# A change to a kernel

A Trainium2 kernel in raw Bass. Each change is traced through the code before it is run; then its result is given, and at the end why.

## The inputs

From the reference program:

~~~python
D_MODEL = 1024
BATCH = 1
SEQ = 512
DEPTH = 1
BLOCK = 128
EPS = 1e-6
MLA_HEADS = 8
MLA_NOPE = 64
MLA_ROPE = 32
MLA_V = 64
MLA_KV_RANK = 256
ROPE_THETA = 10000.0
DIL_PATTERNS = ((128, 1), (512, 4), (2048, 16))
N_DIL_GROUPS = 3
DIL_HEADS = 8
DIL_HEAD_DIM = 64
N_EXPERT_GROUPS = 4
EXPERTS_PER_GROUP = 8
N_EXPERTS = N_EXPERT_GROUPS * EXPERTS_PER_GROUP
TOP_K_EXPERT = 2
D_FF_EXPERT = 256
MLA_Q_COLS = MLA_HEADS * (MLA_NOPE + MLA_ROPE)
DIL_COLS = 3 * N_DIL_GROUPS * DIL_HEADS * DIL_HEAD_DIM
GATE_COLS = 2 * D_MODEL
IN_COLS = MLA_Q_COLS + MLA_KV_RANK + MLA_ROPE + DIL_COLS + GATE_COLS
DEPTH_2 = 2
HEAD_DIM = 64
MOBA_HEADS = 8
SB_HEADS = 8
MOBA_WIDTH = MOBA_HEADS * HEAD_DIM
SB_WIDTH = SB_HEADS * HEAD_DIM
ATTN_IN = 3 * (MOBA_WIDTH + SB_WIDTH)
ATTN_OUT = MOBA_WIDTH + SB_WIDTH
MOBA_BLOCK = 256
MOBA_TOPK = 3
MOBA_Q_CHUNK = 32
SB_Q_BLOCK = 128
ROPE_THETA_2 = 500000.0
ROPE_DIMS = HEAD_DIM // 4
GDN_HEADS = 8
GDN_HEAD_DIM = 128
GDN_CONV = 4
def setup_inputs(seed=0):
    out = dict(first_inputs(seed))
    for name, value in second_inputs(seed + 1).items():
        if name != "x":
            out[name + "_2"] = value
    return out
def setup_inputs(seed=0):
    import zlib
    import numpy as np
    out = dict(_drawn_inputs(seed))
    spreads = {}
    factors = {'norm_attn': 4.388,
     'b_gate': 8.0,
     'norm_ckv': 5.895,
     'q_norm_mla': 8.0,
     'k_norm_mla': 8.0,
     'q_norm_dil': 8.0,
     'k_norm_dil': 5.146,
     'b_router_group': 59.16,
     'b_router_expert': 21.522,
     'norm_mix_g_2': 3.19,
     'norm_ffn_g_2': 13.592,
     'gdn_norm_g_2': 26.694,
     'norm_ffn': 5.57}
    for name, (base, spread) in spreads.items():
        noise = np.random.default_rng([zlib.crc32(name.encode()), seed]).standard_normal(out[name].shape)
        drawn = base * np.exp(spread * noise) if base else spread * noise
        out[name] = jnp.asarray(drawn.astype(out[name].dtype))
    for name, factor in factors.items():
        out[name] = (out[name] * factor).astype(out[name].dtype)
    return out
~~~

## The kernel

This version passes the check below. Parts that the changes do not touch are left out, as marked.

~~~python
from contextlib import ExitStack
import numpy as np
import concourse.bass as bass
from concourse import mybir
F32 = mybir.dt.float32
I32 = mybir.dt.int32
U32 = mybir.dt.uint32
ALU = mybir.AluOpType
ACT = mybir.ActivationFunctionType
AX = mybir.AxisListType
P = 128
S = 512
NT = S // P
D = 1024
KD = D // P
# ... lines 16 to 19 left out
GROUPS, DIL_H, HD = 3, 8, 64
DIL = (1, 4, 16)
STRIDE = S // P
N_GRP, PER_GRP = 4, 8
NE = N_GRP * PER_GRP
FF = 256
NBLK = 2 * S // P + NE - 1
H = 8
ROPE2 = HD // 4
GD = 128
CONV = 4
CHUNK = 64
# ... lines 32 to 38 left out
def constants():
    r = np.arange(P)
    part, col = r[:, None], r[None, :]
    chunk = part // CHUNK == col // CHUNK
    strip = np.zeros((P, 31), np.float32)
# ... lines 44 to 57 left out
    parts = {
# ... lines 59 to 71 left out
        "block": np.tile(np.arange(NBLK), (P, 1)),
# ... lines 73 to 94 left out
class Queue:
    def __init__(self, engine, sem):
        self.engine, self.sem, self.count, self.waited = engine, sem, 0, {}
    def after(self, *marks):
        for sem, value in marks:
            if self.waited.get(sem.name, 0) < value:
                self.engine.wait_ge(sem, value)
                self.waited[sem.name] = value
        return self
    def run(self, instruction):
        instruction.then_inc(self.sem, 1)
        self.count += 1
        return self.sem, self.count
    def last(self):
        return (self.sem, self.count) if self.count else None
class Slot:
    def __init__(self, buf):
        self.buf, self.free = buf, []
class Ring:
    def __init__(self, bufs):
        self.slots = [Slot(b) for b in bufs]
    def take(self):
        return self.slots.pop(0)
    def give(self, slot, *marks):
        slot.free = list(marks)
        self.slots.append(slot)
class Loads:
    def __init__(self, queue, bufs, sems):
        self.queue = queue
        self.ring = Ring(bufs)
        self.sems = dict(zip([id(s) for s in self.ring.slots], sems))
        self.counts = {id(s): 0 for s in self.ring.slots}
    def load(self, view, source, *marks):
        slot = self.ring.take()
        self.queue.after(*slot.free, *marks)
        self.queue.engine.dma_start(view(slot.buf), source).then_inc(self.sems[id(slot)], 16)
        self.counts[id(slot)] += 16
        slot.ready = (self.sems[id(slot)], self.counts[id(slot)])
# ... lines 133 to 143 stand in the diff
                live.append(job)
        going = {id(j): next(j, "done") != "done" for j in reversed(live)}
        live = [j for j in live if going[id(j)]]
        if background is not None:
            background()
class Core:
    def __init__(self, nc, ctx, io, at):
        self.nc, self.ctx, self.io, self.at = nc, ctx, io, at
        self.nsem = 0
        self.PE = Queue(nc.tensor, self.sem("pe_done"))
        self.ACT = Queue(nc.scalar, self.sem("act_done"))
        self.DVE = Queue(nc.vector, self.sem("dve_done"))
        self.POOL = Queue(nc.gpsimd, self.sem("pool_done"))
        self.SP = Queue(nc.sync, self.sem("sp_done"))
        self.banks = Ring([ctx.enter_context(nc.psum_tensor(f"bank{i}", [P, 512], F32)) for i in range(8)])
        nw = 7
        self.weights = Loads(self.SP, [self.sb(f"weights{i}", [P, 2048]) for i in range(nw)],
                             [self.sem(f"weights{i}_in") for i in range(nw)])
        self.scratch = Ring([self.sb(f"scratch{i}", [P, 512]) for i in range(13)])
        self.small = Ring([self.sb(f"small{i}", [P, 32]) for i in range(12)])
        self.xT = self.sb("xT", [P, KD, S])
        self.hT = self.sb("hT", [P, KD, S])
        self.arena = self.sb("arena", [P, 24 * S])
        self.mixed = self.sb("mixed", [P, KD, S])
# ... lines 168 to 170 left out
        self.h_ready = []
        self.h_free = []
        self.later = []
        self.padded = Ring([self.sb(f"padded_q{i}", [P, H, P]) for i in range(2)])
# ... lines 175 to 177 left out
        return self.ctx.enter_context(self.nc.sbuf_tensor("sb_" + name, shape, dt))
    def const(self, name, rows=P):
        a, n = self.at[name]
        if a >= self.at["dist0"][0]:
            a -= self.at["dist0"][0]
            return self.mixed[:, 0:3, :].rearrange("p a t -> p (a t)")[0:rows, a:a + n]
        return self.consts[0:rows, a:a + n]
    def barrier(self):
        marks = [q.last() for q in (self.PE, self.ACT, self.DVE, self.POOL) if q.last()]
        for q in (self.PE, self.ACT, self.DVE, self.POOL):
            q.after(*marks)
    def load_once(self, queue, dst, src, name):
        sem = self.sem(name)
        queue.engine.dma_start(dst, src).then_inc(sem, 16)
        return sem, 16
    def weight_chunk(self, w, c0, n, kt=KD, k0=0):
        src = w[k0 * P:(k0 + kt) * P, c0:c0 + n].rearrange("(k p) n -> p k n", p=P)
        slot = self.weights.load(lambda b: b[:, 0:kt * n].rearrange("p (k n) -> p k n", k=kt), src)
        slot.w = slot.buf[:, 0:kt * n].rearrange("p (k n) -> p k n", k=kt)
        return slot
    def feature_product(self, slot, m, actT, kt, marks, bank=None, first=True, last=True):
        nc, PE = self.nc, self.PE
        if bank is None:
            bank = self.banks.take()
            PE.after(*bank.free)
        PE.after(slot.ready, *marks)
        for k in range(kt):
            mm = nc.tensor.matmul(bank.buf[:], slot.w[:, k, m * P:(m + 1) * P], actT[:, k, :],
                                  start=first and k == 0, stop=last and k == kt - 1)
        return bank, PE.run(mm)
    def token_product(self, slot, n, toks, kt, marks, c0=0, bank=None, at=0):
        nc, PE = self.nc, self.PE
# ... lines 210 to 213 left out
        for k in range(kt):
            mm = nc.tensor.matmul(bank.buf[:, at:at + n], toks(k), slot.w[:, k, c0:c0 + n],
                                  start=k == 0, stop=k == kt - 1)
        return bank, PE.run(mm)
    def inv_rms_rows(self, squares, n, width):
        nc, PE, A, V = self.nc, self.PE, self.ACT, self.DVE
        bank = self.banks.take()
        PE.after(*bank.free)
        for k in range(n):
            sq, mark = squares(k)
            PE.after(mark)
            mm = PE.run(nc.tensor.matmul(bank.buf[:], self.const("ones"), sq.buf[:],
# ... lines 226 to 238 left out
        nc, V, A = self.nc, self.DVE, self.ACT
        out = self.hT if out is None else out
        inv, ready = self.inv_rms_rows(lambda k: self.square_tile(self.xT[:, k, :], self.x_ready[k]), KD, D)
        V.after(ready, *self.h_free)
        self.h_ready = []
# ... lines 244 to 251 left out
    def inv_rms_small(self, sums, width, mark, eps=True):
        nc, A, V = self.nc, self.ACT, self.DVE
# ... lines 254 to 258 left out
        nc, A, V = self.nc, self.ACT, self.DVE
# ... lines 260 to 273 left out
        nc, G = self.nc, self.POOL
# ... lines 275 to 287 left out
    def transpose_blocks(self, blocks, rows, marks):
        nc, PE = self.nc, self.PE
        bank = self.banks.take()
        PE.after(*bank.free, *marks)
        for i, b in enumerate(blocks):
            mm = nc.tensor.transpose(bank.buf[0:rows, i * P:(i + 1) * P], b, self.const("ident"))
        return bank, PE.run(mm)
    def copy(self, out, src, marks, on=None):
        self.turn = not self.turn
        if on == "act" or (on is None and self.turn):
            self.ACT.after(*marks)
            return self.ACT.run(self.nc.scalar.copy(out, src))
        self.DVE.after(*marks)
        return self.DVE.run(self.nc.vector.tensor_copy(out, src))
    turn = False
    def add_residual(self, bank, m, j, gate=None):
        nc, V = self.nc, self.DVE
# ... lines 305 to 320 left out
        nc, PE, A, V = self.nc, self.PE, self.ACT, self.DVE
        n = blocks * P
        bank = self.banks.take()
# ... lines 324 to 357 left out
        slot = self.padded.take()
# ... lines 359 to 372 left out
        nc, V, A = self.nc, self.DVE, self.ACT
# ... lines 374 to 381 left out
        for out, turn, add in ((sin, 0.0, 0.0), (cos, 0.25, TWO_PI / 4)):
# ... lines 383 to 404 left out
        nc, PE, V = self.nc, self.PE, self.DVE
# ... lines 406 to 441 left out
def setup(c):
# ... lines 443 to 450 left out
    c.col = {name: c.cols[:, i:i + n] for name, (i, n) in COLS.items()}
    c.ada_b = c.col["ada_b"].rearrange("p (l j) -> p l j", l=2)
    c.conv_w = c.col["conv"].rearrange("p (t j) -> p t j", t=CONV)
    nrow = sum(n for _, n in ROWS.values())
    c.rows = c.sb("rows", [P, nrow])
    c.row = {name: c.rows[:, i:i + n] for name, (i, n) in ROWS.items()}
    c.pos = c.sb("pos", [P, 2 * NT], I32)
    sem = c.sem("parameters_in")
    for dst, src in ((c.cols[:], io["cols"]), (c.rows[:], io["rows"].partition_broadcast(P)), (c.pos[:], io["positions"])):
        nc.gpsimd.dma_start(dst, src).then_inc(sem, 16)
# ... lines 461 to 468 left out
    for slot in c.padded.slots:
        slot.free = [c.POOL.run(nc.gpsimd.memset(slot.buf[:], 0.0))]
# ... lines 471 to 490 left out
    nc, PE, A, V, G = c.nc, c.PE, c.ACT, c.DVE, c.POOL
    w_in = c.io["w_in"]
# ... lines 493 to 497 left out
    free = []
    for g in range(GROUPS):
        ready = []
# ... lines 501 to 506 left out
        def tile(i, slot, half, dst, part, g, ready, free):
            heads = DIL_H // 2
            bank, m = c.token_product(slot, 256, fold(c, g, i), KD, c.h_ready)
            if i == NT - 1:
                c.weights.give(slot, m)
            yield
            if part == 2:
                m = c.copy(v[:, i, half * 256:(half + 1) * 256], bank.buf[:, 0:256], [m, *free])
                c.banks.give(bank, m)
                ready.append(m)
                return
            n = c.scratch.take()
            V.after(*n.free)
            src = bank.buf[:, 0:256].rearrange("p (h d) -> p h d", h=heads)
            m = c.head_norm(src, heads, HD, n.buf[:, 0:256].rearrange("p (h d) -> p h d", h=heads), [m])
            c.banks.give(bank, m)
            yield
            yield
            tb, m = c.transpose_blocks([n.buf[:, j * P:(j + 1) * P] for j in range(2)], P, [m])
            c.scratch.give(n, m)
            gain = columns(c.col["qdil" if part == 0 else "kdil"], g)
            A.after(m, *free)
            m = A.run(nc.scalar.activation(dst[:, 2 * half:2 * half + 2, i * P:(i + 1) * P],
                                           tb.buf[:, 0:256].rearrange("p (a t) -> p a t", a=2),
                                           ACT.Identity, scale=gain))
            c.banks.give(tb, m)
            ready.append(m)
        pipelined(projections(), 4, c.idle)
        last = []
# ... lines 536 to 541 left out
        def head(g, i, lo, h, t, ready, last):
            blocks = i - lo + 1
            dist = c.const(f"dist{g}")
            bias = [(c.const("slope")[:, h * P:(h + 1) * P], dist[:, (2 - blocks) * P:] if g == 0 else dist, 0)]
            def query():
                if h == 0:
                    t["q"], t["q_in"] = c.pad_queries(q, slice(i * P, (i + 1) * P), ready)
                return t["q"].buf[:, h, :], t["q_in"]
            def out():
                if h == 0:
                    t["out"] = c.head_pair_banks()
                if h == DIL_H - 1:
                    c.padded.give(t["q"], c.PE.last())
                return c.pair_columns(t["out"], h)
            def done(m):
                if h < DIL_H - 1:
                    return
                for r in range(2):
                    mc = c.copy(c.kept(outs[g][:, i, :], r), c.kept(t["out"][r].buf[:], r), [m])
                    c.banks.give(t["out"][r], mc)
                    last.append(mc)
                last.append(m)
                yield
            return c.softmax_job(query, k[:, h // 2, lo * P:(i + 1) * P], blocks, bias, 1.0,
                                 lambda b: v[:, lo + b, (h // 2) * P:(h // 2 + 1) * P], out,
                                 negmax[:, g, i, h:h + 1], den[:, g, i, h:h + 1], ready, done)
        pipelined(heads_of(), 6, c.idle)
        free = last
# ... lines 570 to 576 left out
                mm = nc.tensor.transpose(bank.buf[0:DIL_H, i * P:(i + 1) * P], src[:, g, i, :], c.const("ident"))
# ... lines 578 to 604 left out
    bank = c.banks.take()
# ... lines 606 to 609 left out
            mm = nc.tensor.matmul(bank.buf[:, at:at + DIL_H], t8[:, g, folded(g, i)], c.const("ident", DIL_H)[:, 0:DIL_H],
                                  start=True, stop=True)
# ... lines 612 to 614 left out
    ready = c.copy(coef.buf[:, 0:ncf], bank.buf[:, 0:ncf], [m, *coef.free], "dve")
# ... lines 616 to 624 left out
        tb, m = c.transpose_blocks([outs[g][:, i, j * P:(j + 1) * P] for j in range(4)], P, [m])
# ... lines 626 to 635 left out
    pipelined((spread(g, i) for g in range(GROUPS) for i in range(NT)), 3)
# ... lines 637 to 639 left out
    nc, PE, A, V, G = c.nc, c.PE, c.ACT, c.DVE, c.POOL
    w_in, w_ukv = c.io["w_in"], c.io["w_ukv"]
# ... lines 642 to 645 left out
    ready = []
# ... lines 647 to 655 left out
        tb, m = c.transpose_blocks([n.buf[:, j * MLA_D:(j + 1) * MLA_D] for j in range(heads)], MLA_D, [m])
# ... lines 657 to 664 left out
        bank, m = c.token_product(slot, wq, fold(c, 0, i), KD, c.h_ready)
# ... lines 666 to 675 left out
        for part in range(MLA_H // heads_q):
# ... lines 677 to 680 left out
    slot = c.weight_chunk(w_in, C_CKV, KV_RANK)
    slot2 = c.weight_chunk(w_in, C_CKV + KV_RANK, ROPE)
    def ckv(i):
        bank, m = c.token_product(slot, KV_RANK, fold(c, 0, i), KD, c.h_ready)
        bank, m = c.token_product(slot2, ROPE, fold(c, 0, i), KD, c.h_ready, bank=bank, at=KV_RANK)
        slot.used = m
# ... lines 687 to 693 left out
        tb, m = c.transpose_blocks([n.buf[:, j * P:(j + 1) * P] for j in range(2)], P, [m])
# ... lines 695 to 702 left out
    pipelined((ckv(i) for i in range(NT)), 3, c.idle)
    c.weights.give(slot, slot.used)
    c.weights.give(slot2, slot.used)
    slot = c.weight_chunk(w_ukv, 0, MLA_H * (NOPE + MLA_V), kt=KV_RANK // P)
    def kvtile(i, half):
        heads = 4
        bank, m = c.token_product(slot, 512, lambda kk: ckvT[:, kk, i * P:(i + 1) * P], 2, ckv_ready, c0=512 * half)
        slot.used = m
# ... lines 711 to 723 left out
    pipelined((kvtile(i, half) for half in range(2) for i in range(NT)), 5, c.idle)
# ... lines 725 to 727 left out
    nc, PE, V = c.nc, c.PE, c.DVE
    def head(i, h, t):
        def query():
            if not pairs:
                return q[0:MLA_D, h, i * P:(i + 1) * P], []
            if h == 0:
                t["q"], t["q_in"] = c.pad_queries(q, slice(i * P, (i + 1) * P), ready)
            return t["q"].buf[:, h, :], t["q_in"]
        def out():
            if h == 0:
                t["out"] = c.head_pair_banks()
            if pairs and h == H - 1:
                c.padded.give(t["q"], c.PE.last())
            return c.pair_columns(t["out"], h)
        def done(m):
            if h < H - 1:
                return
            sums, o = t["sums"], c.scratch.take()
            V.after(m, *o.free)
            mr = V.run(nc.vector.reciprocal(sums.buf[:, 0:H], sums.buf[:, 0:H]))
            V.after(mr)
            for r in range(2):
                mo = V.run(nc.vector.tensor_tensor(
                    c.kept(o.buf[:], r), c.kept(t["out"][r].buf[:], r),
                    sums.buf[:, r:H:2].unsqueeze(2).to_broadcast([P, H // 2, HD]), ALU.mult))
                c.banks.give(t["out"][r], mo)
            c.small.give(sums, mo)
            c.small.give(t["negmax"], mo)
            yield
            tb, mt = c.transpose_blocks([o.buf[:, j * P:(j + 1) * P] for j in range(4)], P, [mo])
            c.scratch.give(o, mt)
            mt = c.copy(c.mixed[:, out0:out0 + 4, i * P:(i + 1) * P],
                        tb.buf[:].rearrange("p (a t) -> p a t", a=4), [mt])
            c.banks.give(tb, mt)
            c.mixed_ready.append(mt)
        if h == 0:
            t["sums"], t["negmax"] = c.small.take(), c.small.take()
            V.after(*t["negmax"].free)
            c.ACT.after(*t["sums"].free)
        return (yield from c.softmax_job(
            query, keys(h)[:, 0:(i + 1) * P], i + 1, [(c.const("ident"), c.const("causal"), i * P)], scale,
            lambda b: v[:, b, (h // 2) * P:(h // 2 + 1) * P], out,
            t["negmax"].buf[:, h:h + 1], t["sums"].buf[:, h:h + 1], ready, done))
# ... lines 771 to 777 left out
    nc, PE, A, V = c.nc, c.PE, c.ACT, c.DVE
    merged = c.arena[:, 0:KD * S].rearrange("p (a t) -> p a t", a=KD)
    c.barrier()
    ready = []
# ... lines 782 to 784 left out
        def column(m_, jj=jj, gates=gates, projs=projs):
# ... lines 786 to 808 left out
        pipelined((column(m_) for m_ in range(2)), 2, c.idle)
# ... lines 810 to 813 left out
def project_out(c, w, actT, kt, ready, gate=None):
    per = 16 // 2
    for jj in range(KD // 2):
        banks = [None, None]
# ... lines 818 to 824 left out
        for m_ in range(2):
            j = 2 * jj + m_
            c.add_residual(banks[m_], m, j, None if gate is None else gate(j))
def moe(c):
    nc, io, PE, A, V, G = c.nc, c.io, c.PE, c.ACT, c.DVE, c.POOL
# ... lines 830 to 832 left out
    def take(n, dt=None):
        a = L[:, at[0]:at[0] + n]
        at[0] += n
        return a if dt is None else a.bitcast(dt)
    NL = N_GRP + NE
# ... lines 838 to 872 left out
    bank = c.banks.take()
    PE.after(*bank.free)
    for i in range(NT):
        c.token_product(wg, N_GRP, fold(c, 0, i), KD, c.h_ready, bank=bank, at=i * NL)
        _, m = c.token_product(we, NE, fold(c, 0, i), KD, c.h_ready, bank=bank, at=i * NL + N_GRP)
# ... lines 878 to 944 left out
            mm = nc.tensor.matmul(rank.buf[:, i * NE:(i + 1) * NE], c.const("before" if j == i else "ones"),
                                  both[:, j, :], start=j == 0, stop=j == i)
# ... lines 947 to 988 left out
    G.after((tsem, 16), slots_ready)
    for n in range(2):
        for i in range(NT):
            nc.gpsimd.indirect_dma_start(
                out=c.table_dram, out_offset=bass.IndirectOffsetOnAxis(ap=sloti[:, n * NT + i:n * NT + i + 1], axis=0),
                in_=c.const("token")[:, i:i + 1], in_offset=None).then_inc(tsem, 16)
    G.after((tsem, 16 * (1 + 2 * NT)))
# ... lines 996 to 1073 left out
    tail = [c.sem(f"combine{i}") for i in range(NT)]
    both_y = xb + yb
    tail_free = [[] for _ in range(3)]
    for i in range(NT):
        pair = (both_y[2 * (i % 3)], both_y[2 * (i % 3) + 1])
        G.after(*tail_free[i % 3])
        for n in range(2):
            nc.gpsimd.indirect_dma_start(out=pair[n], out_offset=None, in_=c.y_dram,
                                         in_offset=bass.IndirectOffsetOnAxis(ap=sloti[:, n * NT + i:n * NT + i + 1], axis=0)
                                         ).then_inc(tail[i], 16)
# ... lines 1084 to 1097 left out
def head_groups(c):
    nc, PE, A, V, G = c.nc, c.PE, c.ACT, c.DVE, c.POOL
    w_in = c.io["attn_w_in_2"]
    qa, ka, va, qb, kb, vb = (c.arena[:, j * 4 * S:(j + 1) * 4 * S].rearrange("p (a t) -> p a t", a=4)
# ... lines 1102 to 1106 left out
    def tile(i, slot, part, dst, hf):
        bank, m = c.token_product(slot, 256, fold(c, 0, i), KD, c.h_ready)
        if i == NT - 1:
            c.weights.give(slot, m)
        yield
        if part in (2, 5):
            m = c.copy(dst[:, i, hf * 256:(hf + 1) * 256], bank.buf[:, 0:256], [m])
            c.banks.give(bank, m)
            ready.append(m)
            return
        n = c.scratch.take()
        m = c.copy(n.buf[:, 0:256], bank.buf[:, 0:256], [m, *n.free])
        c.banks.give(bank, m)
        n3 = n.buf[:, 0:256].rearrange("p (h d) -> p h d", h=heads)
        m = c.rope(n3[:, :, 0:half], n3[:, :, half:2 * half], c.cos2[:, i, :], c.sin2[:, i, :], heads, half,
                   [m, c.rope_ready])
        yield
        yield
        tb, m = c.transpose_blocks([n.buf[:, j * P:(j + 1) * P] for j in range(2)], P, [m])
        c.scratch.give(n, m)
        m = c.copy(dst[:, 2 * hf:2 * hf + 2, i * P:(i + 1) * P],
                   tb.buf[:, 0:256].rearrange("p (a t) -> p a t", a=2), [m])
        c.banks.give(tb, m)
        ready.append(m)
# ... lines 1131 to 1152 left out
    padded = c.arena[:, 4 * S:12 * S].rearrange("p (h t) -> p h t", h=H)
# ... lines 1154 to 1156 left out
    def head(h):
        t = h // 2
        sp = []
        for j in range(NT):
# ... lines 1161 to 1169 left out
            m = A.run(nc.scalar.activation(s.buf[:, 0:n], s.buf[:, 0:n], ACT.Exp, scale=-1.0))
            A.after(m)
            m = A.run(nc.scalar.activation(s.buf[:, 0:n], s.buf[:, 0:n], ACT.Ln, bias=1.0))
            V.after(m)
            m = V.run(nc.vector.scalar_tensor_tensor(out=s.buf[:, 0:n], in0=zb.buf[:, 0:n], scalar=0.0,
                                                     in1=s.buf[:, 0:n], op0=ALU.max, op1=ALU.add))
            c.banks.give(zb, m)
# ... lines 1177 to 1183 stand in the diff
            cb = c.banks.take()
            PE.after(*cb.free)
            nc.tensor.matmul(cb.buf[:, 0:n], kb[:, t, i * P:(i + 1) * P], padded[:, h, i * P:S], start=True, stop=False)
            nc.tensor.matmul(cb.buf[:, 0:P], c.const("ident"), c.const("sb_mask"), start=False, stop=False)
            for j in range(i, NT):
                PE.after(sp[j][1])
                mm = nc.tensor.matmul(cb.buf[:, (j - i) * P:n], c.const("neg_from" if j == i else "neg_ones"),
                                      sp[j][0].buf[:, 0:S - j * P], start=False, stop=j == NT - 1)
            m = PE.run(mm)
# ... lines 1193 to 1198 left out
        ob = c.banks.take()
        PE.after(*ob.free, *[m for _, m in ws])
        for q in range(NT):
            for i in range(q + 1):
                mm = nc.tensor.matmul(ob.buf[:, q * P:(q + 1) * P], ws[i][0].buf[:, (q - i) * P:(q - i + 1) * P],
                                      vb[:, i, t * P:(t + 1) * P], start=i == 0, stop=i == q)
        m = PE.run(mm)
        for w, _ in ws:
            c.scratch.give(w, m)
        m = c.copy(o[:, :, h * HD:(h + 1) * HD], c.kept(ob.buf[:], h % 2), [m])
# ... lines 1209 to 1215 stand in the diff
        c.banks.give(tb, m)
        c.mixed_ready.append(m)
def swiglu(c, layer):
    nc, A, V = c.nc, c.ACT, c.DVE
    w_in, w_out = c.io["ffn_w_in_2"][layer], c.io["ffn_w_out_2"][layer]
    hid = c.arena[:, 0:KH * S].rearrange("p (a t) -> p a t", a=KH)
    c.barrier()
    ready = []
    for jj in range(KH // 2):
        gs, us = c.weight_chunk(w_in, jj * 256, 256), c.weight_chunk(w_in, HID + jj * 256, 256)
        for m_ in range(2):
            gb, m1 = c.feature_product(gs, m_, c.hT, KD, c.h_ready)
            ub, m2 = c.feature_product(us, m_, c.hT, KD, c.h_ready)
            dst = hid[:, 2 * jj + m_, :]
# ... lines 1230 to 1237 left out
        c.weights.give(us, m2)
        c.idle()
    c.h_free = [c.PE.last()]
    project_out(c, w_out, hid, KH, ready[-1:], gate=lambda j: c.mod[:, layer, 5, j:j + 1])
def delta_net(c):
    nc, PE, A, V, G = c.nc, c.PE, c.ACT, c.DVE, c.POOL
    w_in = c.io["gdn_w_in_2"]
    HG = 4
    c.barrier()
    qT, kT, ktok, vtok = (c.arena[:, j * HG * S:(j + 1) * HG * S].rearrange("p (a t) -> p a t", a=HG)
# ... lines 1248 to 1253 stand in the diff
    PE.after(*bank.free)
    for i in range(NT):
# ... lines 1256 to 1262 stand in the diff
    m = V.run(nc.vector.tensor_tensor(x, b3[:, :, 0:H], over(c.row["dt_bias"]), ALU.add))
    A.after(m)
    m1 = A.run(nc.scalar.activation(beta, b3[:, :, H:], ACT.Sigmoid))
    c.banks.give(bank, m1)
    m = A.run(nc.scalar.activation(t, x, ACT.Abs))
    A.after(m)
    m = A.run(nc.scalar.activation(t, t, ACT.Exp, scale=-1.0))
    A.after(m)
    m = A.run(nc.scalar.activation(t, t, ACT.Ln, bias=1.0))
    m = A.run(nc.scalar.activation(c.row["a_log"], c.row["a_log"], ACT.Exp))
# ... lines 1273 to 1279 left out
    flat = lambda a: a.rearrange("p t h -> p (t h)")
    nc.tensor.matmul(bank.buf[:, 0:NT * H], c.const("chunk_upto"), flat(g), start=True, stop=True)
    m = PE.run(nc.tensor.matmul(bank.buf[:, NT * H:2 * NT * H], c.const("chunk_all"), flat(g), start=True, stop=True))
    V.after(m)
    m = V.run(nc.vector.tensor_copy(flat(gcum), bank.buf[:, 0:NT * H]))
    V.after(m)
# ... lines 1286 to 1293 stand in the diff
    c.mixed_ready = []
# ... lines 1295 to 1366 stand in the diff
        def product(left, right, width=P, marks=()):
            bank = c.banks.take()
            PE.after(*bank.free, *marks)
            for hh in range(HG):
                mm = nc.tensor.matmul(bank.buf[:, hh * width:(hh + 1) * width], left(hh), right(hh),
                                      start=True, stop=True)
            return bank, PE.run(mm)
        def block(s, hh):
            return s.buf[:, hh * P:(hh + 1) * P]
        def tile(i, hg=hg, tail=tail, st=st):
            tok = slice(i * P, (i + 1) * P)
            hs = slice(hg * HG, (hg + 1) * HG)
            per_head = lambda a: a[:, i, hs].unsqueeze(2).to_broadcast([P, HG, P])
# ... lines 1380 to 1382 left out
            dec, erow = c.scratch.take(), c.scratch.take()
# ... lines 1384 to 1389 left out
            m_e = A.run(nc.scalar.activation(erow.buf[:], rb.buf[:], ACT.Exp))
# ... lines 1391 to 1395 left out
            gb, m1 = product(lambda hh: kT[:, hh, tok], lambda hh: kT[:, hh, tok], marks=tail)
# ... lines 1397 to 1399 left out
            V.after(m1, m_dec, *at_.free)
            m = V.run(nc.vector.tensor_tensor(at_.buf[:], gb.buf[:], dec.buf[:], ALU.mult))
            c.banks.give(gb, m)
            V.after(m, m2)
            m_at = V.run(nc.vector.tensor_tensor(at_.buf[:], at_.buf[:], bb.buf[:], ALU.mult))
            c.banks.give(bb, m_at)
            qb, m3 = product(lambda hh: kT[:, hh, tok], lambda hh: qT[:, hh, tok])
            V.after(m3)
# ... lines 1408 to 1420 stand in the diff
            V.after(m_at, *xt.free, *xn.free, *am.free)
            m = V.run(nc.vector.tensor_tensor(g4(am.buf[:]), g4(at_.buf[:]), level(0), ALU.mult))
            V.after(m)
            m = V.run(nc.vector.tensor_tensor(g4(xt.buf[:]), over_heads(c.const("ident")), g4(am.buf[:]), ALU.subtract))
            tb, mt = c.transpose_blocks([block(xt, hh) for hh in range(HG)], P, [m])
            m_x = c.copy(xn.buf[:], tb.buf[:], [mt], "act")
            c.banks.give(tb, m_x)
            m_xt, m_b = m, m
            yield
            for l in range(1, LEVELS):
# ... lines 1431 to 1436 left out
                if l < LEVELS - 1:
                    b1, ma = product(lambda hh: block(xt, hh), lambda hh: block(am, hh), marks=[m, m_xt])
                b2, mb = product(lambda hh: block(am, hh), lambda hh: block(xt, hh), marks=[m, m_xt])
                m_b = mb
                if l < LEVELS - 1:
                    V.after(ma)
                    m_x = V.run(nc.vector.tensor_tensor(xn.buf[:], xn.buf[:], b1.buf[:], ALU.subtract))
                    c.banks.give(b1, m_x)
                V.after(mb)
# ... lines 1446 to 1452 stand in the diff
            m_w = c.copy(w.buf[:], wb.buf[:], [m2, m_b], "act")
            c.banks.give(ub, m_u)
            c.banks.give(wb, m_w)
            c.scratch.give(xt, m2)
# ... lines 1457 to 1466 stand in the diff
                                          state[:, hh, :], start=True, stop=True)
                m = PE.run(mm)
# ... lines 1469 to 1508 stand in the diff
        sq, m = c.square_tile(c.mixed[:, h, :], c.mixed_ready)
        PE.after(m, *sums.free)
        m = PE.run(nc.tensor.matmul(sums.buf[0:8, :], c.const("strip")[:, 15 - h:23 - h], sq.buf[:],
# ... lines 1512 to 1518 stand in the diff
    mr = V.run(nc.vector.reciprocal(rows.buf[0:8, :], rows.buf[0:8, :]))
    done = []
    for hf in range(H // 2):
        slot = c.weight_chunk(w_in, 3 * H * GD + hf * 256, 256)
        for m_ in range(2):
            h = 2 * hf + m_
            zb, m = c.feature_product(slot, m_, c.hT, KD, c.h_ready)
            z = c.scratch.take()
            A.after(m, *z.free)
            m = A.run(nc.scalar.activation(z.buf[:], zb.buf[:], ACT.Silu))
# ... lines 1529 to 1536 stand in the diff
                                                      op0=ALU.mult, op1=ALU.mult))
            c.banks.give(bank, m1)
            V.after(m, m1)
            m = V.run(nc.vector.tensor_tensor(c.mixed[:, h, :], c.mixed[:, h, :], z.buf[:], ALU.mult))
            c.scratch.give(z, m)
            done.append(m)
        c.weights.give(slot, PE.last())
    c.scratch.give(rows, PE.last())
    c.h_free = [PE.last()]
# ... lines 1546 to 1548 left out
def build(nc, io, at, out):
    with ExitStack() as ctx:
# ... lines 1551 to 1584 left out
        for k in range(KD):
            c.SP.after(c.h_ready[k])
            nc.sync.dma_start(out[k * P:(k + 1) * P, :], c.hT[:, k, :]).then_inc(sem, 16)
        nc.sync.wait_ge(sem, 16 * KD)
def kernel(**inputs):
# ... lines 1590 to 1602 left out
    row = {"qmla": a["q_norm_mla"][0], "kmla": a["k_norm_mla"][0], "b_rg": a["b_router_group"][0],
# ... lines 1604 to 1618 left out
    io = {n: nc.dram_tensor(n, v.shape, mybir.dt.from_np(v.dtype), kind="ExternalInput").ap()
# ... lines 1620 to 1624 left out
~~~

## The check

Each version is built for the chip and then run in the instruction-level simulator with its race detector on. The run must end, and the outputs must be finite and agree with the reference within bounds. A version can fail by a data race, a semaphore race, a deadlock, NaN or inf, wrong values, a read of memory that it has not written, or a refusal by the build. The simulator fills memory that was never written with NaN and refuses most reads of bytes that still belong to an earlier tile.

## Change 1, to the kernel above

~~~diff
--- before.py
+++ after.py
@@ -133,11 +133,12 @@
         return slot
     def give(self, slot, *marks):
         self.ring.give(slot, *marks)
-def pipelined(jobs, depth, background=None):
+def pipelined(jobs, depth, background=None, every=1):
     jobs, live = iter(jobs), []
-    more = True
+    more, rounds = True, 0
     while more or live:
-        if more and len(live) < depth:
+        rounds += 1
+        if more and len(live) < depth and (rounds % every == 0 or not live):
             job = next(jobs, None)
             more = job is not None
             if more:
@@ -1177,7 +1178,7 @@
             V.after(m)
             m = V.run(nc.vector.tensor_tensor(s.buf[:, 0:P], s.buf[:, 0:P], c.const("sb_keep"), ALU.mult))
             sp.append((s, m))
-            yield
+        yield
         ws = []
         for i in range(NT):
             n = S - i * P
@@ -1209,7 +1210,7 @@
         c.banks.give(ob, m)
         done.append(m)
     done = []
-    pipelined((head(h) for h in range(H)), 2, c.idle)
+    pipelined((head(h) for h in range(H)), 3, c.idle)
     for i in range(NT):
         tb, m = c.transpose_blocks([o[:, i, j * P:(j + 1) * P] for j in range(4)], P, done)
         m = c.copy(c.mixed[:, 4:8, i * P:(i + 1) * P], tb.buf[:].rearrange("p (a t) -> p a t", a=4), [m])
@@ -1248,6 +1249,10 @@
                           for j in range(4))
     for j in range(8):
         c.scratch.give(Slot(c.arena[:, (16 + j) * S:(17 + j) * S]))
+    for t in c.padded.slots:
+        for j in range(2):
+            slot = Slot(t.buf[:, 4 * j:4 * j + 4, :].rearrange("p h t -> p (h t)"))
+            c.scratch.give(slot, *t.free)
     g4 = lambda a: a.rearrange("p (h t) -> p h t", h=HG)
     slot = c.weight_chunk(w_in, 4 * H * GD, 2 * H)
     bank = c.banks.take()
@@ -1256,7 +1261,8 @@
         _, m = c.token_product(slot, 2 * H, fold(c, 0, i), KD, c.h_ready, bank=bank, at=i * 2 * H)
     c.weights.give(slot, m)
     col = c.gate_cols
-    x, t, g, beta, gcum, gtot, bexp, kdec = (col[:, j, :, :] for j in range(8))
+    x, t, g, beta, gcum, kdec1, bexp, kdec0 = (col[:, j, :, :] for j in range(8))
+    kdec = kdec0
     b3 = bank.buf[:, 0:NT * 2 * H].rearrange("p (t n) -> p t n", t=NT)
     over = lambda r: r.unsqueeze(1).to_broadcast([P, NT, H])
     V.after(m)
@@ -1286,8 +1292,14 @@
     m = V.run(nc.vector.tensor_tensor(flat(kdec), bank.buf[:, NT * H:2 * NT * H], flat(gcum), ALU.subtract))
     c.banks.give(bank, m)
     A.after(m)
-    A.run(nc.scalar.activation(kdec, kdec, ACT.Exp))
+    mk = A.run(nc.scalar.activation(kdec, kdec, ACT.Exp))
     m = A.run(nc.scalar.activation(bexp, gcum, ACT.Exp))
+    V.after(mk)
+    in_second = c.const("chunk_all")[:, P - 1:P]
+    mk = V.run(nc.vector.tensor_scalar(flat(kdec1), flat(kdec), in_second, None, ALU.mult))
+    V.after(mk)
+    mk = V.run(nc.vector.tensor_tensor(flat(kdec0), flat(kdec0), flat(kdec1), ALU.subtract))
+    V.after(mk)
     V.after(m, m1)
     cols_ready = V.run(nc.vector.tensor_tensor(bexp, bexp, beta, ALU.mult))
     state = c.state
@@ -1295,72 +1307,79 @@
     for hg in range(H // HG):
         sums = c.banks.take()
         PE.after(*sums.free)
-        vfree, staged, tail = [], [], []
-        for part, dst in ((0, qT), (1, kT), (2, None)):
-            for hf in range(2):
-                slot = c.weight_chunk(w_in, part * H * GD + hg * HG * GD + hf * 256, 256)
-                def tile(m_, slot=slot, part=part, dst=dst, hf=hf):
-                    hh = 2 * hf + m_
-                    ct = part * H + hg * HG + hh
-                    bank, m = c.feature_product(slot, m_, c.hT, KD, c.h_ready)
-                    slot.used = m
-                    yield
-                    acc = c.scratch.take()
-                    V.after(m, *acc.free)
-                    tap = lambda d: c.conv_w[:, CONV - 1 - d, ct:ct + 1]
-                    m = V.run(nc.vector.tensor_scalar(acc.buf[:], bank.buf[:], tap(0), None, ALU.mult))
-                    for d in range(1, CONV):
-                        V.after(m)
-                        m = V.run(nc.vector.scalar_tensor_tensor(
-                            out=acc.buf[:, d:S], in0=bank.buf[:, 0:S - d], scalar=tap(d), in1=acc.buf[:, d:S],
-                            op0=ALU.mult, op1=ALU.add))
-                    c.banks.give(bank, m)
-                    yield
-                    if part < 2:
-                        A.after(m)
-                        m = A.run(nc.scalar.activation(dst[:, hh, :], acc.buf[:], ACT.Silu))
-                        A.after(m)
-                        m = A.run(nc.scalar.activation(acc.buf[:], dst[:, hh, :], ACT.Square))
-                        row = part * HG + hh
-                        PE.after(m)
-                        m = PE.run(nc.tensor.matmul(sums.buf[0:8, :], c.const("strip")[:, 15 - row:23 - row],
-                                                    acc.buf[:], start=row == 0, stop=row == 7))
-                        c.scratch.give(acc, m)
-                        staged.append(m)
-                    else:
-                        A.after(m)
-                        m = A.run(nc.scalar.activation(acc.buf[:], acc.buf[:], ACT.Silu))
-                        yield
-                        tb, m = c.transpose_blocks([acc.buf[:, i * P:(i + 1) * P] for i in range(NT)], P, [m])
-                        c.scratch.give(acc, m)
-                        m = c.copy(vtok[:, :, hh * P:(hh + 1) * P], tb.buf[:].rearrange("p (i d) -> p i d", i=NT), [m])
-                        c.banks.give(tb, m)
-                        tail.append(m)
-                pipelined((tile(m_) for m_ in range(2)), 2)
-                c.weights.give(slot, slot.used)
+        staged, tail = [], []
+        def channel(slot, m_, part, hh, sums=sums, staged=staged, tail=tail, hg=hg):
+            ct = part * H + hg * HG + hh
+            bank, m = c.feature_product(slot, m_, c.hT, KD, c.h_ready)
+            if m_ == 1:
+                c.weights.give(slot, m)
+            yield
+            acc = c.scratch.take()
+            V.after(m, *acc.free)
+            tap = lambda d: c.conv_w[:, CONV - 1 - d, ct:ct + 1]
+            m = V.run(nc.vector.tensor_scalar(acc.buf[:], bank.buf[:], tap(0), None, ALU.mult))
+            for d in range(1, CONV):
+                V.after(m)
+                m = V.run(nc.vector.scalar_tensor_tensor(
+                    out=acc.buf[:, d:S], in0=bank.buf[:, 0:S - d], scalar=tap(d), in1=acc.buf[:, d:S],
+                    op0=ALU.mult, op1=ALU.add))
+            c.banks.give(bank, m)
+            dst = acc.buf[:] if part == 2 else (qT, kT)[part][:, hh, :]
+            A.after(m)
+            m = A.run(nc.scalar.activation(dst, acc.buf[:], ACT.Silu))
+            if part < 2:
+                A.after(m)
+                m = A.run(nc.scalar.activation(acc.buf[:], dst, ACT.Square))
+            yield
+            yield
+            if part < 2:
+                row = part * HG + hh
+                PE.after(m)
+                m = PE.run(nc.tensor.matmul(sums.buf[0:8, :], c.const("strip")[:, 15 - row:23 - row],
+                                            acc.buf[:], start=row == 0, stop=row == 7))
+                c.scratch.give(acc, m)
+                staged.append(m)
+            else:
+                tb, m = c.transpose_blocks([acc.buf[:, i * P:(i + 1) * P] for i in range(NT)], P, [m])
+                c.scratch.give(acc, m)
+                m = c.copy(vtok[:, :, hh * P:(hh + 1) * P], tb.buf[:].rearrange("p (i d) -> p i d", i=NT), [m])
+                c.banks.give(tb, m)
+                tail.append(m)
+        def channels(hg=hg, channel=channel):
+            for part in range(3):
+                for hf in range(2):
+                    slot = c.weight_chunk(w_in, part * H * GD + hg * HG * GD + hf * 256, 256)
+                    for m_ in range(2):
+                        yield channel(slot, m_, part, 2 * hf + m_)
+        pipelined(channels(), 4)
         rows = c.scratch.take()
-        A.after(*staged, *rows.free)
+        V.after(*rows.free)
+        A.after(*staged, V.run(nc.vector.memset(rows.buf[:], 0.0)))
         m = A.run(nc.scalar.activation(rows.buf[0:8, :], sums.buf[0:8, :], ACT.Sqrt, bias=c.eps[0:8, 0:1]))
         c.banks.give(sums, m)
         V.after(m)
         mr = V.run(nc.vector.reciprocal(rows.buf[0:8, :], rows.buf[0:8, :]))
-        for row in range(8):
+        def normalise(row, mr=mr, rows=rows, tail=tail):
             dst = (qT if row < HG else kT)[:, row % HG, :]
             bank = c.banks.take()
             PE.after(mr, *bank.free)
-            m = PE.run(nc.tensor.matmul(bank.buf[:], c.const("ident", 8)[:, row:row + 1].to_broadcast([8, P]),
-                                        rows.buf[0:8, :], start=True, stop=True))
+            m = PE.run(nc.tensor.matmul(bank.buf[:], c.const("ident")[:, row:row + 1].to_broadcast([P, P]),
+                                        rows.buf[:], start=True, stop=True))
             V.after(m)
             m = V.run(nc.vector.scalar_tensor_tensor(out=dst, in0=dst, scalar=GD ** -0.5 if row < HG else 1.0,
                                                      in1=bank.buf[:], op0=ALU.mult, op1=ALU.mult))
             c.banks.give(bank, m)
             tail.append(m)
-        c.scratch.give(rows, PE.last())
-        for hh in range(HG):
-            tb, m = c.transpose_blocks([kT[:, hh, i * P:(i + 1) * P] for i in range(NT)], P, tail)
+            if row < HG:
+                return
+            hh = row - HG
+            yield
+            tb, m = c.transpose_blocks([kT[:, hh, i * P:(i + 1) * P] for i in range(NT)], P, [m])
             m = c.copy(ktok[:, :, hh * P:(hh + 1) * P], tb.buf[:].rearrange("p (i d) -> p i d", i=NT), [m])
             c.banks.give(tb, m)
             tail.append(m)
+        pipelined((normalise(row) for row in range(8)), 3)
+        c.scratch.give(rows, PE.last())
         V.after(*tail)
         state_ready = [V.run(nc.vector.memset(state[:], 0.0))]
         st = {"ready": state_ready}
@@ -1408,13 +1427,24 @@
             m_attn = V.run(nc.vector.tensor_tensor(dec.buf[:], qb.buf[:], dec.buf[:], ALU.mult))
             attn = dec
             c.banks.give(qb, m_attn)
-            G.after(m_e, *tail)
-            qe, kb, vb, kd = (c.scratch.take() for _ in range(4))
-            G.after(*qe.free, *kb.free, *vb.free, *kd.free, cols_ready)
-            m_qe = G.run(nc.gpsimd.tensor_tensor(g4(qe.buf[:]), qT[:, :, tok], g4(erow.buf[:]), ALU.mult))
+            kb, vb, q0, q1, kd = (c.scratch.take() for _ in range(5))
+            G.after(m_e, cols_ready, *tail, *kb.free, *vb.free, *q0.free, *q1.free, *kd.free)
+            for n, s in enumerate((q0, q1)):
+                mine, other = (slice(n * CHUNK, (n + 1) * CHUNK), slice((1 - n) * CHUNK, (2 - n) * CHUNK))
+                t0 = i * P + n * CHUNK
+                G.run(nc.gpsimd.tensor_tensor(g4(s.buf[:])[:, :, mine], qT[:, :, t0:t0 + CHUNK],
+                                              g4(erow.buf[:])[:, :, mine], ALU.mult))
+                m_q = G.run(nc.gpsimd.memset(g4(s.buf[:])[:, :, other], 0.0))
             G.run(nc.gpsimd.tensor_tensor(g4(kb.buf[:]), g4(ktok[:, i, :]), per_head(bexp), ALU.mult))
-            G.run(nc.gpsimd.tensor_tensor(g4(vb.buf[:]), g4(vtok[:, i, :]), per_head(beta), ALU.mult))
-            m_kd = G.run(nc.gpsimd.tensor_tensor(g4(kd.buf[:]), g4(ktok[:, i, :]), per_head(kdec), ALU.mult))
+            m_kb = G.run(nc.gpsimd.tensor_tensor(g4(vb.buf[:]), g4(vtok[:, i, :]), per_head(beta), ALU.mult))
+            ends = c.small.take()
+            A.after(m_e, *ends.free)
+            m_ends = A.run(nc.scalar.copy(ends.buf[:, 0:2 * HG].rearrange("p (h n) -> p h n", n=2),
+                                          g4(erow.buf[:])[:, :, CHUNK - 1:P:CHUNK]))
+            m_kd = G.run(nc.gpsimd.tensor_tensor(g4(kd.buf[:]), g4(ktok[:, i, :]), per_head(kdec1), ALU.mult))
+            G.after(m_kd)
+            m_k0 = G.run(nc.gpsimd.tensor_tensor(g4(ktok[:, i, :]), g4(ktok[:, i, :]), per_head(kdec0), ALU.mult))
+            c.scratch.give(erow, m_ends, m_q)
             yield
             level = lambda l: over_heads(c.const("levels")[:, l * P:(l + 1) * P])
             xt, xn, am = c.scratch.take(), c.scratch.take(), c.scratch.take()
@@ -1446,7 +1476,7 @@
                 m_xt = V.run(nc.vector.tensor_tensor(xt.buf[:], xt.buf[:], b2.buf[:], ALU.subtract))
                 c.banks.give(b2, m_xt)
                 yield
-            ub, m1 = product(lambda hh: block(xt, hh), lambda hh: block(vb, hh), marks=[m_xt, m_kd])
+            ub, m1 = product(lambda hh: block(xt, hh), lambda hh: block(vb, hh), marks=[m_xt, m_kb])
             wb, m2 = product(lambda hh: block(kb, hh), lambda hh: block(xt, hh))
             u, w = xn, am
             m_u = c.copy(u.buf[:], ub.buf[:], [m1, m_b], "act")
@@ -1457,10 +1487,11 @@
             c.scratch.give(kb, m2)
             c.scratch.give(at_, m_xt)
             yield
-            for cc in range(P // CHUNK):
+            ob = c.banks.take()
+            for cc, q_ in enumerate((q0, q1)):
                 rows_ = slice(cc * CHUNK, (cc + 1) * CHUNK)
                 nb = c.banks.take()
-                PE.after(*nb.free, m_w, m_qe, *st["ready"])
+                PE.after(*nb.free, m_w, m_q, *st["ready"])
                 for hh in range(HG):
                     mm = nc.tensor.matmul(nb.buf[rows_, hh * P:(hh + 1) * P],
                                           w.buf[:, hh * P + cc * CHUNK:hh * P + (cc + 1) * CHUNK],
@@ -1469,40 +1500,38 @@
                 V.after(m, m_u)
                 m_v = V.run(nc.vector.tensor_tensor(u.buf[rows_, :], u.buf[rows_, :], nb.buf[rows_, :], ALU.subtract))
                 c.banks.give(nb, m_v)
-                ob = c.banks.take()
-                PE.after(*ob.free, m_attn)
-                PE.after(m_v)
+                if cc == 0:
+                    PE.after(*ob.free)
                 for hh in range(HG):
-                    cs = slice(hh * P + cc * CHUNK, hh * P + (cc + 1) * CHUNK)
-                    o_ = ob.buf[:, hh * CHUNK:(hh + 1) * CHUNK]
-                    nc.tensor.matmul(o_, state[:, hh, :], qe.buf[:, cs], start=True, stop=False)
-                    mm = nc.tensor.matmul(o_, u.buf[rows_, hh * P:(hh + 1) * P], attn.buf[rows_, cs],
-                                          start=False, stop=True)
+                    mm = nc.tensor.matmul(ob.buf[:, hh * P:(hh + 1) * P], state[:, hh, :], block(q_, hh),
+                                          start=cc == 0 and hh == 0, stop=False, skip_group_check=True)
                 m_o = PE.run(mm)
                 sb_ = c.banks.take()
-                PE.after(*sb_.free)
+                PE.after(*sb_.free, m_v, m_k0)
                 for hh in range(HG):
-                    mm = nc.tensor.matmul(sb_.buf[:, hh * P:(hh + 1) * P], kd.buf[rows_, hh * P:(hh + 1) * P],
-                                          u.buf[rows_, hh * P:(hh + 1) * P], start=True, stop=True)
+                    keys = ktok[:, i, hh * P:(hh + 1) * P] if cc == 0 else block(kd, hh)
+                    mm = nc.tensor.matmul(sb_.buf[:, hh * P:(hh + 1) * P], keys, block(u, hh), start=True, stop=True)
                 m_s = PE.run(mm)
-                V.after(m_s, m_o)
+                V.after(m_s, m_o, m_ends)
                 for hh in range(HG):
-                    end = hh * P + (cc + 1) * CHUNK - 1
                     m = V.run(nc.vector.scalar_tensor_tensor(
-                        out=state[:, hh, :], in0=state[:, hh, :], scalar=erow.buf[:, end:end + 1],
+                        out=state[:, hh, :], in0=state[:, hh, :], scalar=ends.buf[:, 2 * hh + cc:2 * hh + cc + 1],
                         in1=sb_.buf[:, hh * P:(hh + 1) * P], op0=ALU.mult, op1=ALU.add))
                 c.banks.give(sb_, m)
                 st["ready"] = [m]
-                t0 = i * P + cc * CHUNK
-                m = c.copy(c.mixed[:, hg * HG:(hg + 1) * HG, t0:t0 + CHUNK],
-                           ob.buf[:, 0:HG * CHUNK].rearrange("p (h t) -> p h t", h=HG), [m_o], "act")
-                c.banks.give(ob, m)
-                c.mixed_ready.append(m)
                 yield
-            last = [PE.last(), V.last(), m_qe]
-            for s in (dec, erow, qe, vb, kd, xn, am):
-                c.scratch.give(s, *last)
-        pipelined((tile(i) for i in range(NT)), 1)
+            PE.after(m_v, m_attn)
+            for hh in range(HG):
+                mm = nc.tensor.matmul(ob.buf[:, hh * P:(hh + 1) * P], block(u, hh), block(attn, hh),
+                                      start=False, stop=True, skip_group_check=True)
+            m_o = PE.run(mm)
+            m = c.copy(c.mixed[:, hg * HG:(hg + 1) * HG, tok], g4(ob.buf[:]), [m_o], "act")
+            c.banks.give(ob, m)
+            c.mixed_ready.append(m)
+            c.small.give(ends, V.last())
+            for s in (dec, q0, q1, vb, kd, xn, am):
+                c.scratch.give(s, m_o, m_k0)
+        pipelined((tile(i) for i in range(NT)), 2, every=3)
         c.barrier()
     sums = c.banks.take()
     for h in range(H):
@@ -1512,7 +1541,8 @@
                                     start=h == 0, stop=h == H - 1))
         c.scratch.give(sq, m)
     rows = c.scratch.take()
-    A.after(m, *rows.free)
+    V.after(*rows.free)
+    A.after(m, V.run(nc.vector.memset(rows.buf[:], 0.0)))
     m = A.run(nc.scalar.activation(rows.buf[0:8, :], sums.buf[0:8, :], ACT.Sqrt, bias=c.eps[0:8, 0:1], scale=1.0 / GD))
     c.banks.give(sums, m)
     V.after(m)
@@ -1529,8 +1559,8 @@
             c.banks.give(zb, m)
             bank = c.banks.take()
             PE.after(mr, *bank.free)
-            m1 = PE.run(nc.tensor.matmul(bank.buf[:], c.const("ident", 8)[:, h:h + 1].to_broadcast([8, P]),
-                                         rows.buf[0:8, :], start=True, stop=True))
+            m1 = PE.run(nc.tensor.matmul(bank.buf[:], c.const("ident")[:, h:h + 1].to_broadcast([P, P]),
+                                         rows.buf[:], start=True, stop=True))
             V.after(m1)
             m1 = V.run(nc.vector.scalar_tensor_tensor(out=c.mixed[:, h, :], in0=c.mixed[:, h, :],
                                                       scalar=c.col["gdn_norm"], in1=bank.buf[:],
~~~

### Trace

1. The hunks in order.
 - `pipelined` gains `every` and a `rounds` count.
 - Stick-breaking `head`: the `yield` leaves the j loop, depth goes 2 to 3 (scratch, banks).
 - `delta_net` start: four 512-column halves of the two `padded_q` buffers join `c.scratch`.
 - Gate columns: `gtot` becomes `kdec1`, `kdec` becomes `kdec0`, and two DVE ops split them by chunk.
 - `channel`/`channels` replace the nested tiles, depth 4 (scratch, weights, `sums`).
 - `rows` is zeroed, and the normalise matmul contracts over 128 rows; `normalise` is pipelined at depth 3.
 - Tile body: `q0`, `q1`, `ends`, in-place `ktok`, one `ob` bank per tile, `skip_group_check`, new give marks, depth 2 with `every=3`.
 - Output norm: the same `rows` change.

2. `pipelined`. The default `every=1` makes `rounds % 1 == 0` always true, so other callers are unchanged. Can `every=3` stall with nothing live? `or not live` admits a job at once. Every wait in the diff uses a mark of an earlier `run` or DMA, so waits only point backwards in emission order. That closes a deadlock for the whole diff.

3. Stick-breaking. Stage 1 takes 4 scratch slots. Newest runs first: round 1 h0 holds 4; round 2 h1 takes 4, then h0 makes its `ws`; round 3 h2 takes 4, then h1 makes `ws`. Does this exceed the 13 slots? `sp[i]` is last read in trip i, because trip i reads `sp[j]` only for j >= i. If it is given back trip by trip, each head holds 4 plus one in passing, so 4+4+5 = 13, which fits exactly. If all of `sp` stays until the end and `ws` takes slots of its own, the take fails. The lines that fill `ws` are left out, so this stays an open risk. The data order itself holds: `PE.after(sp[j][1])` guards each read, and banks are taken and given inside each trip.

4. Padded halves. The buffer is `[P, 8, 128]` F32; `4*j:4*j+4` flattened is 512 columns, the scratch shape. The slots carry `*t.free`, the PE mark given after the last query score, and `c.barrier()` precedes. Would a later `pad_queries` need the zeros? Its printed users are the dilated and block attentions; the order in `build` is left out, but `delta_net` and `swiglu` do not call it in the printed lines.

5. Gate columns. `A.run(... kdec ... Exp)` gives `mk`; `V.after(mk)`; `kdec1 = kdec * chunk_all[:, 127]`; wait; `kdec0 -= kdec1`; wait. From its use as a per-chunk sum, column 127 of `chunk_all` is 1 on rows 64..127. So `kdec1` is nonzero in the second chunk and `kdec0` in the first, exactly. Does Pool see them? It waits for `cols_ready`, a later DVE increment, and DVE is strict FIFO. Closed.

6. `channels`. Each job lives four rounds: feature product, convolution and Silu, an empty stage, then the `sums` matmul or transpose. One job enters each round, so rows 0..7 reach PE in order: row 0 starts and row 7 stops. `c.weights.give(slot, m)` runs at `m_ == 1`, after the `m_ == 0` product on the same PE, and matmuls complete in program order. The Square overwrites `acc` after `A.after(m)`, and PE waits on the Square's mark. Three `acc` and about three banks beside `sums` are live. Closed.

7. `rows`. DVE zeroes all 128 partitions after `rows.free`; ACT waits on that memset and writes 0:8; DVE takes the reciprocal after ACT; PE waits on `mr`. Rows 8..127 are zero, and the identity column selects row `row`, so neither NaN nor a wrong sum enters. `normalise` updates `dst` in place on DVE. Is it ordered after the ACT Silu? `mr` waited on Sqrt, which ACT issued after every Silu. Transposes of `kT[:, hh]` wait on that head's own DVE mark. The final `rows` change has the same chain.

8. Tile spacing. The stages are setup (two), level 0, levels 1..LEVELS-1 (two each), u/w, chunk 0, chunk 1, final; with LEVELS = 6 (a 64-token chunk; its line is left out) that is 17. Tile 0 enters in round 1 and reaches chunk 0 in round 15, chunk 1 in 16, final in 17. Tile 1 enters in round 3 and reaches chunk 0 in round 17. Newest runs first, so does it read stale state? Tile 0's second state update was emitted in round 16, and `st["ready"]` holds its mark. Tile 0's final stage reads only `u` and `attn`. Tile 2 enters in round 18, with chunk 0 in round 32; tile 1 updated last in 18. Tile 3 enters in 21. The gap of at least three exceeds the two needed, whatever LEVELS is.

9. Rings. A tile holds at most about ten or eleven scratch slots; two need 22 at most of 13 + 8 + 4 = 25. Banks: a live `ob`, plus transient products, within 8. `ends` takes one of 12 small slots.

10. Pool writes. `q0` gets columns 0:64 of each head and zeros in 64:128; `q1` the reverse, so every column is written. `m_q` is the last memset and PE waits on it. `kb` and `kd` read `ktok` before the in-place product, and `G.after(m_kd)` separates them. All of these stay on the same partitions, so the Q7 cross-core warning does not apply. `m_kb` covers both `kb` and `vb`. `ends` copies columns 63 and 127 of each head into indices 2*hh+cc, matching the scalar read, with `m_ends` waited on.

11. State product. In chunk 0, `keys` is `ktok * kdec0`, zero on rows 64..127, while `u` rows 64..127 are finite and unsubtracted; the product drops them. `PE.after(..., m_v, m_k0)` covers both. The chunk 1 DVE write of `u[64:128]` follows `V.after(m_s, ...)`, so the earlier PE read is finished.

12. `ob`. Only cc = 0, hh = 0 has `start`. Per the Trainium skill's PSUM page, `first_mm` clears the bits of the whole 2 KiB bank over the written quadrants, and later matmuls overwrite where clear and add where set. Heads 1..3 therefore overwrite their columns, chunk 1 adds, and the final product adds. No other group opens in `ob`, and ACT copies after the last `m_o`.

13. The final product reads all of `attn`, where the old code read only diagonal blocks. Are the cross-chunk blocks zero? The lines that build `dec` are left out. `at_` is formed from the same full `dec` and then multiplied by level masks, so an infinite cross-chunk value would already have become NaN; that shows finiteness, not zero. This is an open point, with no printed line against a chunk mask.

14. Frees. `erow` goes with `m_ends` and `m_q`, its visible last readers. The others go with the final PE mark, later than every PE read of `q0`, `q1`, `vb`, `kd`, `u`, `w` and `attn`, and PE waited on their writers. `ends` goes with a DVE mark after its reads. Closed.

15. Weighing. No printed line produces a race, a stale read or a wrong index. The riskiest new access is tile 1's read of `state` while tile 0 is still live, closed by `PE.after(*nb.free, m_w, m_q, *st["ready"])` with the three-round spacing. What remains rests on unseen lines: the cross-chunk zeros of `dec` (wrong values) and the scratch count at depth 3 (a build failure). The forecast is a pass.

Verdict before the run: it passes the check (chance of passing: 77 in 100).

### Result

The version passed the check.

## Why change 1 passed

A near version failed with a data race:

~~~text
RaceCondition: Single-core race (core 0)
READ(sb_arena) without proper synchronization with prior op WRITE(sb_arena) which is Activation instruction #979, but this READ is only synchronized with Activation instructions through #978.
Prior Instruction I-13912 : ACT Activation wait:S[dve_done]>=1682 out=[dt.float32@sb_arena_set+8704:[[12288, 128], [1, 512]]] in=[dt.float32@bank3_set:[[512, 128], [1, 512]], 0, 1, 0] func=ActivationFunctionType.Exp  update:S[act_done]++1
Current Instruction I-13955 : ACT TensorCopy out=[dt.float32@sb_small8_set:[[32, 128], [1, 8]]] in=[dt.float32@sb_arena_set+8767:[[12288, 128], [64, 8]]]  update:S[act_done]++1
~~~

From that version to this one:

~~~diff
--- before.py
+++ after.py
@@ -1439,5 +1439,5 @@
             m_kb = G.run(nc.gpsimd.tensor_tensor(g4(vb.buf[:]), g4(vtok[:, i, :]), per_head(beta), ALU.mult))
             ends = c.small.take()
-            A.after(*ends.free)
+            A.after(m_e, *ends.free)
             m_ends = A.run(nc.scalar.copy(ends.buf[:, 0:2 * HG].rearrange("p (h n) -> p h n", n=2),
                                           g4(erow.buf[:])[:, :, CHUNK - 1:P:CHUNK]))
~~~

The new `ends` copy is the easiest place to break. ACT writes `erow` with the Exp that returns `m_e`, then ACT itself reads columns 63 and 127 of each head in `nc.scalar.copy(ends.buf[:, 0:2 * HG]...)`. `A.after(m_e, *ends.free)` makes that read wait for the Exp's increment. Pool's `G.after(m_e, cols_ready, ...)` does nothing for ACT, since each queue waits for itself.

The near version had only `A.after(*ends.free)`. Its message names I-13912, the Exp that writes 512 columns from sb_arena offset 8704, as ACT instruction #979. The copy I-13955 reads from 8767 = 8704 + 63 in 8 steps of 64, into `sb_small8`, and was synchronized only through #978: one increment short.

The deciding rule comes from the message: queue order on ACT does not count as synchronization for a read after write. The Trainium skill's VectorE page agrees, with stale same-engine reads measured on DVE and for a ScalarE accumulator output used as the next op's scale. This exact Exp-to-copy pair on a chip: not run.

`state` is kept right by `st["ready"]` and by the tile spacing: tile 1 reaches chunk 0 one round after tile 0's last update.

The trace in hindsight. The forecast was right. No step decided it on the pair that really broke: step 10 checks the columns of `ends` and the wait on `m_ends`, but never the wait on `m_e` before the copy. Step 15 calls the `state` read the riskiest.

Step 8 is false in "The gap of at least three": by its own rounds, tiles 0 and 1 enter in rounds 1 and 3, a gap of two, exactly what is needed; the later gaps are fifteen and three. Step 15 repeats it as "three-round spacing".

Steps 3 and 13 rested on left-out lines, as did LEVELS = 6 in step 8. The pass settles, for the simulator, that the scratch slots suffice at depth 3 and that the full-block `attn` product gives right values.

To carry over. When a change adds an instruction that reads a buffer written shortly before on the same engine, check that this engine's own queue waits on the writer's mark or on a later mark that implies it, or has an explicit drain between; another queue's wait on that mark alone does not cover it.
